# A change to a kernel

A Trainium2 kernel in raw Bass. Each change is traced through the code before it is run; then its result is given, and at the end why.

## The inputs

From the reference program:

~~~python
D_MODEL = 1024
BATCH = 1
SEQ = 256
DEPTH = 1
HEAD_DIM = 64
W_BR = D_MODEL // 2
N_BRANCH = 3
H_A = W_BR // HEAD_DIM
MOBA_BLOCK = 256
MOBA_TOPK = 3
MOBA_QCHUNK = 32
DIL_PAIRS = ((128, 1), (512, 4), (2048, 16))
N_DIL = len(DIL_PAIRS)
H_B = W_BR // HEAD_DIM
DIL_QCHUNK = 64
H_C = W_BR // HEAD_DIM
KV_C = 2
SWA_WINDOW = 128
N_BUCKETS = 32
REL_MAX_DIST = 2048
H_TOT = H_A + N_DIL * H_B + H_C
OFF_A = 0
OFF_B = H_A
OFF_C = H_A + N_DIL * H_B
EPS = 1e-6
NEG_INF = -1e30
SPLIT_SIZES = ([W_BR] * 4
               + [N_DIL * W_BR] * 3 + [W_BR]
               + [W_BR, KV_C * HEAD_DIM, KV_C * HEAD_DIM, W_BR]
               + [N_BRANCH * D_MODEL])
C_IN = int(sum(SPLIT_SIZES))
SPLIT_POINTS = [int(v) for v in np.cumsum(SPLIT_SIZES)[:-1]]
D_MIX = D_MODEL
ATTN_HEADS = (D_MIX // 2) // HEAD_DIM
ATTN_DIM = ATTN_HEADS * HEAD_DIM
CONV_DIM = D_MIX - ATTN_DIM
CONV_K = 3
IDX_HEADS = 8
IDX_DIM = 64
IDX_SCALE = (IDX_DIM ** -0.5) * (IDX_HEADS ** -0.5)
def setup_inputs(seed=0):
    out = dict(first_inputs(seed))
    for name, value in second_inputs(seed + 1).items():
        if name != "x":
            out[name + "_2"] = value
    return out
def setup_inputs(seed=0):
    import zlib
    import numpy as np
    out = dict(_drawn_inputs(seed))
    spreads = {}
    factors = {'ln_g': 3.984,
     'qk_g': 5.259,
     'sinks': 56.136,
     'norm1_g_2': 8.825,
     'q_norm_g_2': 64.0,
     'k_norm_g_2': 64.0,
     'kidx_norm_g_2': 48.888,
     'norm2_g_2': 8.0,
     'w_router_2': 3.931,
     'router_bias_2': 8.0,
     'w1_2': 3.971,
     'w3_2': 3.718,
     'w2_2': 3.7,
     'ws1_2': 3.541,
     'ws3_2': 3.36,
     'ws2_2': 3.353}
    for name, (base, spread) in spreads.items():
        noise = np.random.default_rng([zlib.crc32(name.encode()), seed]).standard_normal(out[name].shape)
        drawn = base * np.exp(spread * noise) if base else spread * noise
        out[name] = __import__('jax').numpy.asarray(drawn.astype(out[name].dtype))
    for name, factor in factors.items():
        out[name] = (out[name] * factor).astype(out[name].dtype)
    return out
~~~

## The kernel

This version passes the check below. Parts that the changes do not touch are left out, as marked.

~~~python
import math
import numpy as np
import concourse.bass as bass
# ... lines 4 to 9 stand in the diff
AX = mybir.AxisListType
P = 128
TOK = 256
NT = TOK // P
DM = 1024
KT = DM // P
HD = 64
W_BR = 512
WK = W_BR // P
# ... lines 19 to 21 left out
N_EXP = 64
ED = 256
FT = ED // P
TOP_KEYS = 64
SCALE = HD ** -0.5
IDX_SCALE = (64 ** -0.5) * (8 ** -0.5)
ROUTED = 2.5
NREL = 383
# ... lines 30 to 36 stand in the diff
    + [("k", 3584 + 512 * g, 512, 4 + 4 * g) for g in range(3)]
    + [("v", 5120 + 512 * g, 512, 512 + 512 * g) for g in range(3)]
    + [("silu", 6656, 512, 1)]
    + [("q", 7168, 512, 16), ("kv", 7680, 256, 16), ("silu", 7936, 512, 2)]
# ... lines 41 to 139 left out
RING = 3
# ... lines 141 to 152 left out
    JOBS.append(_key)
BANKED = [it for it in SCHEDULE if it[0] in ("proj", "branch", "out1", "proj2", "out2")]
USE = {it: n for n, it in enumerate(BANKED)}
HEADS = [it[1] for it in SCHEDULE if it[0] == "score"]
# ... lines 157 to 163 stand in the diff
        TURNS.append(_it)
    if _it[0] == "turn_branch":
        TURNS += [_it + (t,) for t in range(NT)]
    if _it[0] in ("turn_merged", "norm", "start"):
# ... lines 168 to 172 left out
TURN = {it: n for n, it in enumerate(TURNS)}
NORMED = [it for it in BANKED if (it[0] == "proj" and CHUNKS[it[1]][0] in ("q", "k", "kv"))
          or (it[0] == "proj2" and CHUNKS2[it[1]][0] in ("q2", "k2", "kiwi"))]
NTH_NORM = {it: n for n, it in enumerate(NORMED)}
GATED = [it for it in BANKED if it[0] == "proj" and CHUNKS[it[1]][0] in ("silu", "gate")]
NTH_GATE = {it: n for n, it in enumerate(GATED)}
# ... lines 179 to 185 stand in the diff
        def sb(name, shape, dt=F32, stack=ctx):
            return stack.enter_context(nc.sbuf_tensor(name, shape, dt))
        sems = {}
        def S(name):
            if name not in sems:
                sems[name] = ctx.enter_context(nc.semaphore(name))
# ... lines 192 to 198 stand in the diff
        ones = sb("ones", [P, P])
        x = sb("x", [P, NT, DM])
        xT = sb("xT", [P, KT, TOK])
        ln_g = sb("ln_g_cols", [P, 3, KT])
        qk_g = sb("qk_g_cols", [P, 6])
        q_scale = sb("q_scale", [P, 3])
        g2 = sb("g2", [P, 3, HD])
# ... lines 206 to 208 left out
        gate_bc = sb("gate_bc", [P, 2, DM])
        mod = sb("mod_cols", [P, 4, KT])
        ada_acc = sb("ada_acc", [P, 2, CH])
        sq = sb("squares", [P, CH])
# ... lines 213 to 215 left out
        L = sb("logits", [P, 2, 3, 386])
        PT = sb("probsT", [P, 2, 3, 384])
# ... lines 218 to 223 left out
        qn = sb("qn", [P, 2, CH])
        first = ExitStack()
        tabT = sb("tabT", [32, 40], F32, first)
        bias = sb("bias", [P, BIAS_SLOTS, 256], F32, first)
        qT = sb("qT", [P, N_QP, TOK], F32, first)
        kT = sb("kT", [P, N_KP, TOK], F32, first)
        V = sb("V", [P, NT, V_COLS], F32, first)
        O = sb("O", [P, 3, NT, W_BR], F32, first)
        OT = sb("OT", [P, WK, TOK], F32, first)
        G = sb("G", [P, NT, 3 * DM], F32, first)
        egate = sb("egate", [P, CH], F32, first)
# ... lines 235 to 284 stand in the diff
            if kind == "k8":
                return slot.rearrange("p (k n) -> p k n", k=KT)
            if kind == "k4":
                return slot.rearrange("p (k n) -> p k n", k=WK)
# ... lines 289 to 292 left out
            if kind == "up":
                return slot.rearrange("p (m k n) -> p m k n", m=2, k=KT)
            return slot[:, 0:FT * DM].rearrange("p (f n) -> p f n", f=FT)
# ... lines 296 to 299 left out
        def _(sp):
            d_rows = "(p k) n -> p k n"
            def load(j):
                kind, arg = JOBS[j][0], JOBS[j][1:]
                done = S(f"ring_loaded_{j % RING}")
                if j >= RING:
                    last = LAST_STEP[j - RING]
                    if last[0] == "ada":
                        sp.wait_ge(S("ada_summed"), last[1] + 1)
                    else:
                        sp.wait_ge(S("bank_full"), USE[last] + 1)
                if kind == "w_in":
                    _, c0, w, _ = CHUNKS[arg[0]]
                    src = a["w_in"][0].rearrange(d_rows, k=KT)[:, :, c0:c0 + w]
                    sp.dma_start(view(j, "kv" if w == 256 else "k8"), src).then_inc(done, 16)
                elif kind == "w_in_2":
                    _, c0, w, _ = CHUNKS2[arg[0]]
                    src = a["w_in_2"][0].rearrange(d_rows, k=KT)[:, :, c0:c0 + w]
                    sp.dma_start(view(j, "kiwi" if w == 72 else "k8"), src).then_inc(done, 16)
                elif kind == "w_ada":
                    src = a["w_ada_2"][0].rearrange(d_rows, k=KT)[:, :, CH * arg[0]:CH * arg[0] + CH]
                    sp.dma_start(view(j, "k8"), src).then_inc(done, 16)
                elif kind == "w_branch":
                    src = a["w_branch"][0, arg[0]].rearrange("(k p) n -> p k n", p=P)
                    sp.dma_start(view(j, "k4"), src).then_inc(done, 16)
                elif kind == "w_out":
                    src = a["w_out"][0].rearrange("(k p) n -> p k n", p=P)[:, :, CH * arg[0]:CH * arg[0] + CH]
                    sp.dma_start(view(j, "k8"), src).then_inc(done, 16)
                elif kind == "w_out_2":
                    src = a["w_out_2"][0].rearrange("(k p) n -> p k n", p=P)[:, :, CH * arg[0]:CH * arg[0] + CH]
                    sp.dma_start(view(j, "k8"), src).then_inc(done, 16)
                elif kind == "shared_up":
                    for m, name in enumerate(("ws1_2", "ws3_2")):
                        sp.dma_start(view(j, "up")[:, m], a[name][0].rearrange(d_rows, k=KT)).then_inc(done, 16)
                else:
                    sp.dma_start(view(j, "down"), a["ws2_2"][0].rearrange("(p f) n -> p f n", f=FT))\
                      .then_inc(done, 16)
            at = 0
            for it in SCHEDULE:
                if it[0] == "start":
                    for t in range(NT):
                        sp.dma_start(x[:, t, :], a["x"][0, t * P:(t + 1) * P, :]).then_inc(S(f"x_loaded_{t}"), 16)
                if it[0] == "score" and it[1] < 24:
                    for g, (_, _, _, _, row) in enumerate(units_of(it[1])):
                        u = UNIT[it[1], g]
                        if u == 0:
                            sp.wait_ge(S("rel_ready"), 1)
                            sp.dma_start(rel_dram, relrow).then_inc(S("rel_stored"), 16)
                            sp.wait_ge(S("rel_stored"), 16)
                        if u >= BIAS_SLOTS:
                            sp.wait_ge(S("logits"), u - BIAS_SLOTS + 1)
                        src = bass.AP(rel_dram.tensor, row * NREL_PAD, [[1, P], [1, 2 * P]])
                        sp.dma_start(bias[:, u % BIAS_SLOTS, :], src).then_inc(S(f"bias_loaded_{u % BIAS_SLOTS}"), 16)
                if it[0] in WEIGHTS_OF and (WEIGHTS_OF[it[0]], it[1]) == JOBS[at]:
                    load(at)
# ... lines 355 to 383 stand in the diff
                sp.dma_start(out[0, t * P:(t + 1) * P, :], x[:, t, :]).then_inc(S("out_stored"), 16)
            sp.wait_ge(S("out_stored"), 16 * NT)
        @block.gpsimd
        def _(gp):
            gp.memset(half_neg[:, :], -0.5).then_inc(S("half_neg_set"), 1)
            gp.memset(ones[:, :], 1.0).then_inc(S("ones_set"), 1)
            small = S("small_loaded")
            gp.dma_start(consts[:, :], a["c_square"]).then_inc(S("consts_loaded"), 16)
# ... lines 392 to 394 left out
            for i, name in enumerate(("ln_g", "norm1_g_2", "norm2_g_2")):
# ... lines 396 to 398 left out
            for h in range(2):
                gp.dma_start(qk_g[HD * h:HD * h + HD, :], a["qk_g"][0].rearrange("g d -> d g")).then_inc(small, 16)
            gp.dma_start(sinks[:, :], a["sinks"].to_broadcast([P, 8])).then_inc(small, 16)
            for i, name in enumerate(("q_norm_g_2", "k_norm_g_2", "kidx_norm_g_2")):
                gp.dma_start(g2[:, i, :], a[name].to_broadcast([P, HD])).then_inc(small, 16)
            for i, s in enumerate((2, 5)):
                gp.dma_start(gate_bc[:, i, :], a["b_ada_2"][0:1, s * DM:(s + 1) * DM].to_broadcast([P, DM])).then_inc(small, 16)
            gp.wait_ge(S("half_neg_set"), 1)
            def inverse_root(width, count, ready, nth, done):
                gp.wait_ge(S(ready), nth)
# ... lines 409 to 412 left out
                gp.tensor_tensor(rstd[:, 0:width], msum[:, 0:width], half_neg[:, 0:width], ALU.pow)\
                  .then_inc(S(done), 1)
            inverse_root.n = 0
            nx = 0
            for it in SCHEDULE:
# ... lines 418 to 424 left out
                if it[0] == "out1" and it[1:] == (1, 1):
                    gp.wait_ge(S("bank_free"), USE[it] + 1)
                    late = S("late_loaded")
                    gp.dma_start(pos_i[:, :], a["positions_2"][0].rearrange("(t p) -> p t", p=P)).then_inc(late, 16)
                    for j in range(3):
                        gp.dma_start(conv_w[:, j, :], a["conv_w_2"][0, j].rearrange("(k p) -> p k", p=P)).then_inc(late, 16)
                    gp.dma_start(w_router[:, :, :], a["w_router_2"][0].rearrange("(p k) n -> p k n", k=KT)).then_inc(late, 16)
                    gp.dma_start(rbias[:, :], a["router_bias_2"].to_broadcast([P, N_EXP])).then_inc(late, 16)
        @block.scalar
        def _(act):
# ... lines 435 to 441 left out
            for it in SCHEDULE:
# ... lines 443 to 471 left out
                if it[0] == "turn":
# ... lines 473 to 476 left out
                    src = turn_b[:, :].rearrange("p (b n) -> p b n", b=4)
                    if kind == "q":
                        br = 0 if dst < 4 else (1 if dst < 16 else 2)
                        act.wait_ge(S("q_scale_ready"), 2)
                        act.activation(qT[:, dst:dst + 4, t * P:(t + 1) * P], src, ACT.Copy,
                                       scale=q_scale[:, br:br + 1]).then_inc(S("turn_free"), 1)
# ... lines 483 to 505 left out
                if it[0] == "turn2":
                    for g in range(4):
                        for t in range(NT):
                            act.wait_ge(S("turned"), TURN[it + (g, t)] + 1)
                            nb = 4 if g < 3 else 1
                            act.activation(T2[:, 4 * g:4 * g + nb, t * P:(t + 1) * P],
                                           turn_b[:, 0:P * nb].rearrange("p (b n) -> p b n", b=nb), ACT.Copy,
                                           scale=SCALE if g == 0 else 1.0).then_inc(S("turn_free"), 1)
                if it[0] == "rope":
                    act.wait_ge(S("angles_ready"), 1)
                    act.activation(trig[:, :, :, :], ang[:, :, :, :], ACT.Sin).then_inc(S("trig_ready"), 1)
                if it[0] == "index":
# ... lines 518 to 522 left out
                    act.activation(relu[:, h % 2, :], score_b[h % 2][:, 0:384], ACT.Relu).then_inc(S("relu_done"), 1)
# ... lines 524 to 534 left out
                if it[0] == "flip":
# ... lines 536 to 538 left out
                    for g in range(ng):
                        u = UNIT[n, g]
                        act.wait_ge(S("flipped"), u + 1)
                        if i >= 2:
                            act.wait_ge(S("value_product"), 2 * (i - 1))
                        act.activation(PT[:, i % 2, g, :], flip_b[u % 2][:, 0:384], ACT.Copy).then_inc(S("probsT"), 1)
# ... lines 545 to 562 stand in the diff
            def x_scale(t):
                nonlocal n_scaled
                dve.wait_ge(S("x_rstd"), n_scaled + 1)
                dve.tensor_scalar(xn, x[:, t, :], rstd[:, 0:1], None, ALU.mult).then_inc(S("x_scaled"), 1)
                n_scaled += 1
            def bc(ap2, n):
                return ap2.unsqueeze(2).to_broadcast([ap2.shape[0], ap2.shape[1], n])
            n_gt = 0
            n_idx = 0
            for it in SCHEDULE:
                kind0 = it[0]
                if kind0 in ("start", "norm"):
# ... lines 575 to 582 left out
                    for t in range(NT):
                        x_scale(t)
                        for q in range(2):
                            dve.wait_ge(S("turned"), TURN[it + (t, q)] + 1)
                            src = turn_b[:, :].rearrange("p (b n) -> p b n", b=4)
                            if kind0 == "start":
                                dve.tensor_tensor(xT[:, 4 * q:4 * q + 4, t * P:(t + 1) * P], src,
                                                  bc(ln_g[:, 0, 4 * q:4 * q + 4], P), ALU.mult).then_inc(S("turn_free"), 1)
# ... lines 591 to 598 left out
                if kind0 == "start":
                    dve.wait_ge(S("c_exp"), 1)
                    dve.tensor_scalar(c_col[:, 1, :], c_col[:, 1, :], 1.0, None, ALU.add).then_inc(S("c_step"), 1)
# ... lines 602 to 819 left out
                    def chain(ins):
                        nonlocal k
                        ins.then_inc(step, 1)
                        k += 1
                        dve.wait_ge(step, k)
# ... lines 825 to 857 left out
                if kind0 == "index":
# ... lines 859 to 861 left out
                    for t, (lo, w) in enumerate(((0, P), (P, 2 * P))):
                        o = score[:, lo:lo + w]
                        r = relu[:, h % 2, lo:lo + w]
                        done = S("index_half" if t == 0 else "index_added")
# ... lines 866 to 871 left out
                if kind0 == "topk":
                    step = S("topk_step")
                    k = 0
                    def chain(ins):
                        nonlocal k
                        ins.then_inc(step, 1)
                        k += 1
                        dve.wait_ge(step, k)
# ... lines 880 to 894 left out
                if kind0 == "router":
                    step = S("router_step")
                    k = 0
                    def chain(ins):
                        nonlocal k
                        ins.then_inc(step, 1)
                        k += 1
                        dve.wait_ge(step, k)
# ... lines 903 to 906 left out
                    dve.scalar_tensor_tensor(out=rarg[:, 1], in0=rarg[:, 0], scalar=2.0, in1=z, op0=ALU.mult,
                                             op1=ALU.subtract)\
                       .then_inc(S("router_args"), 1)
                    dve.wait_ge(S("router_exp"), 1)
                    chain(dve.tensor_scalar(rexp[:, 1], rexp[:, 1], 1.0, None, ALU.add))
                    chain(dve.reciprocal(rexp[:, 1], rexp[:, 1]))
                    chain(dve.tensor_tensor(sig[:, :, :], rexp[:, 0], rexp[:, 1], ALU.mult))
                    chain(dve.tensor_tensor(sel[:, :, :], sig[:, :, :],
                                            rbias[:, :].unsqueeze(1).to_broadcast([P, NT, N_EXP]), ALU.add))
                    for t in range(NT):
                        chain(dve.max(top8[:, t, :], sel[:, t, :]))
                        chain(dve.match_replace(out=sel[:, t, :], in_to_replace=top8[:, t, :], in_values=sel[:, t, :],
                                                imm_value=TAKEN))
                    chain(dve.tensor_scalar(sel[:, :, :], sel[:, :, :], TAKEN / 2, None, ALU.is_lt))
# ... lines 921 to 959 stand in the diff
                    tmp = qn[:, hf, :]
                    o = x[:, t, hf * CH:hf * CH + CH]
                    dve.tensor_tensor(tmp, acc_b[2 * t + hf][:, :], gate_bc[:, 1, hf * CH:hf * CH + CH], ALU.mult)\
                       .then_inc(S("final_step"), 1)
                    dve.wait_ge(S("final_step"), 2 * t + hf + 1)
                    dve.tensor_tensor(o, o, tmp, ALU.add).then_inc(S("out_ready"), 1)
        @block.tensor
        def _(pe):
# ... lines 968 to 974 left out
            for it in SCHEDULE:
# ... lines 976 to 979 left out
                if kind0 in ("start", "norm"):
                    base = {("start",): 0, ("norm", 0): NT, ("norm", 1): 2 * NT}[it]
                    for t in range(NT):
                        pe.wait_ge(S("x_scaled"), base + t + 1)
                        for q in range(2):
                            turn_bank(TURN[it + (t, q)])
                            for b in range(4):
                                k = 4 * q + b
                                mm = pe.transpose(turn_b[:, b * P:(b + 1) * P], xn[:, k:DM:KT], ident)
                            mm.then_inc(S("turned"), 1)
# ... lines 990 to 993 left out
                if kind0 == "proj":
# ... lines 995 to 1004 left out
                    for k in range(KT):
                        mm = pe.matmul(ps[:, 0:w], xT[:, k, t * P:(t + 1) * P], wv[:, k, :], start=(k == 0), stop=(k == KT - 1))
                    mm.then_inc(S("bank_full"), 1)
                if kind0 == "proj2":
# ... lines 1009 to 1018 left out
                    if kind in ("xc", "cg", "bg"):
                        for q in range(2):
                            ct = 2 * t + q
                            for k in range(KT):
                                mm = pe.matmul(ps[:, q * TOK:(q + 1) * TOK], wv[:, k, ct * P:(ct + 1) * P], xT[:, k, :],
                                               start=(k == 0), stop=(k == KT - 1))
                    else:
                        for k in range(KT):
                            mm = pe.matmul(ps[:, 0:w], xT[:, k, t * P:(t + 1) * P], wv[:, k, :], start=(k == 0), stop=(k == KT - 1))
                    mm.then_inc(S("bank_full"), 1)
                if kind0 in ("branch", "out1", "out2"):
                    n = USE[it]
                    ps = use_bank(n)
                    if kind0 == "branch":
                        _, i, hf, t = it
# ... lines 1034 to 1135 left out
                if kind0 == "flip":
                    n = it[1]
                    i = HEADS.index(n)
                    for g in range(len(units_of(n)) if n < 24 else 1):
# ... lines 1140 to 1143 left out
                        for b, lo in enumerate((0, P + 1, 2 * P + 1)):
                            mm = pe.transpose(flip_b[u % 2][:, b * P:(b + 1) * P], L[:, i % 2, g, lo:lo + P], ident)
                        mm.then_inc(S("flipped"), 1)
                if kind0 == "value":
# ... lines 1148 to 1160 left out
                    for t in range(NT):
                        o = value_b[:, 128 * (i % 2) + 64 * t:128 * (i % 2) + 64 * t + 64]
                        parts = [(g, kb) for g in range(ng) for kb in range(t + 1)]
                        for z, (g, kb) in enumerate(parts):
# ... lines 1165 to 1167 left out
                            mm = pe.matmul(o, PT[:, i % 2, g, lo:lo + P], v, start=(z == 0), stop=(z == len(parts) - 1))
                        mm.then_inc(S("value_product"), 1)
                if kind0 == "router":
                    pe.wait_ge(S("turn_free"), TURN["norm", 1, 1, 1] + 1)
                    pe.wait_ge(S("late_loaded"), 16 * N_LATE)
                    for t in range(NT):
                        for k in range(KT):
                            mm = pe.matmul(turn_b[:, N_EXP * t:N_EXP * t + N_EXP], xT[:, k, t * P:(t + 1) * P], w_router[:, k, :],
                                           start=(k == 0), stop=(k == KT - 1))
                    mm.then_inc(S("router_product"), 1)
            def up(w1, w3, f):
                for m, w in enumerate((w1, w3)):
                    for k in range(KT):
                        mm = pe.matmul(up_b[f][:, m * TOK:(m + 1) * TOK], w[:, k, f:ED:FT], xT[:, k, :],
                                       start=(k == 0), stop=(k == KT - 1))
                mm.then_inc(S(f"up_{f}"), 1)
            def down(w2, f, first_of_all):
                for t in range(NT):
                    for hf in range(2):
                        mm = pe.matmul(acc_b[2 * t + hf][:, :], hT[:, f, t * P:(t + 1) * P], w2[:, f, hf * CH:hf * CH + CH],
                                       start=first_of_all, stop=False, skip_group_check=True)
                return mm
            j = JOB["shared_up",]
            job_ready(pe, j)
            pe.wait_ge(S("probsT"), len(UNITS))
            wv = view(j, "up")
            for f in range(FT):
# ... lines 1195 to 1236 stand in the diff
    large = np.minimum(16 + (ratio * np.float32(16)).astype(np.int32), 31)
    return np.where(dist < 16, dist, large)
def shape_constants():
    sq = np.zeros((P, C_N), np.float32)
    p = np.arange(P)[:, None]
# ... lines 1242 to 1250 stand in the diff
    for row in range(40):
        ok = dist >= 0
        if 8 <= row < 32:
# ... lines 1254 to 1257 left out
        mask[row] = np.where(ok, 0.0, NEG)
    return {"c_square": sq, "c_hot": hot, "c_mask": mask}
# ... lines 1260 to 1269 left out
    for name, value in given.items():
# ... lines 1271 to 1277 left out
~~~

## The check

Each version is built for the chip and then run in the instruction-level simulator with its race detector on. The run must end, and the outputs must be finite and agree with the reference within bounds. A version can fail by a data race, a semaphore race, a deadlock, NaN or inf, wrong values, a read of memory that it has not written, or a refusal by the build. The simulator fills memory that was never written with NaN and refuses most reads of bytes that still belong to an earlier tile.

## Change 1, to the kernel above

~~~diff
--- before.py
+++ after.py
@@ -4,6 +4,7 @@
 from concourse import mybir
 from contextlib import ExitStack
 F32 = mybir.dt.float32
+F32R = mybir.dt.float32r
 I32 = mybir.dt.int32
 ALU = mybir.AluOpType
 ACT = mybir.ActivationFunctionType
@@ -30,7 +31,9 @@
 NREL_PAD = 384
 CH = 512
 N_ADA = 6 * DM // CH
-C_ID, C_CAUS, C_FREQ, C_TRI, C_IOTA, C_COL, C_N = 0, 128, 384, 392, 456, 520, 521
+C_ID, C_CAUS, C_FREQ, C_TRI, C_IOTA, C_THR_ROW = 0, 128, 384, 392, 520, 648
+C_COL, C_EXP, C_THR, C_N = 776, 777, 778, 779
+FAR = 1000.0
 CHUNKS = (
     [("q", 0, 512, 0), ("k", 512, 512, 0), ("v", 1024, 512, 0), ("silu", 1536, 512, 0)]
     + [("q", 2048 + 512 * g, 512, 4 + 4 * g) for g in range(3)]
@@ -157,7 +160,7 @@
 UNITS = [(n, g) for n in HEADS for g in range(len(units_of(n)) if n < 24 else 1)]
 UNIT = {ng: u for u, ng in enumerate(UNITS)}
 N_BIAS = sum(n < 24 for n, _ in UNITS)
-BIAS_SLOTS = 6
+BIAS_SLOTS = 5
 TURNS = []
 for _it in SCHEDULE:
     if _it[0] == "turn":
@@ -179,7 +182,8 @@
 ESLOTS = 3
 N_SMALL = 16
 N_LATE = 6
-ELOADS = 4
+NV = 2 * N_EXP
+MAX_WORK = N_EXP + TOK * 8 // (P + 1)
 def build(nc, a, out):
     ctx = ExitStack()
     with ctx:
@@ -192,7 +196,8 @@
             return sems[name]
         ctx.enter_context(nc.allow_non_contiguous_dma(reason="small vectors onto partitions"))
         rel_dram = nc.dram_tensor("rel_rows", (40, NREL_PAD), F32, kind="Internal").ap()
-        gate_dram = nc.dram_tensor("expert_gates", (N_EXP, TOK), F32, kind="Internal").ap()
+        place_rows = nc.dram_tensor("place_rows", (NV, TOK), F32, kind="Internal").ap()
+        place_cols = nc.dram_tensor("place_cols", (P, NV, 2 * NT), F32, kind="Internal").ap()
         ring = sb("ring", [P, RING, 4096])
         consts = sb("consts", [P, C_N])
         ident = consts[:, C_ID:C_ID + P]
@@ -235,50 +240,66 @@
         sinks = sb("sinks", [P, 8], F32, first)
         first.close()
         second = ExitStack()
-        pos_i = sb("pos_i", [P, NT], I32, second)
-        pos = sb("pos", [P, NT], F32, second)
-        ang = sb("ang", [P, NT, 2, 8], F32, second)
-        turns_f = sb("turns_f", [P, NT, 2, 8], F32, second)
-        turns_i = sb("turns_i", [P, NT, 2, 8], I32, second)
-        wrap = sb("wrap", [P, NT, 2, 8], F32, second)
-        trig = sb("trig", [P, NT, 2, 8], F32, second)
-        R = sb("rows2", [P, NT, 26, HD], F32, second)
-        rt = sb("rope_tmp", [P, 4, 25, 8], F32, second)
-        wi = sb("wi", [P, NT, 8], F32, second)
-        V2 = sb("V2", [P, NT, CH], F32, second)
-        T2 = sb("T2", [P, 13, TOK], F32, second)
-        relu = sb("relu", [P, 2, 384], F32, second)
-        score = sb("score", [P, 384], F32, second)
-        top8 = sb("top8", [P, 2, 8], F32, second)
-        selmask = sb("selmask", [P, 384], F32, second)
-        xcT = sb("xcT", [P, WK, TOK], F32, second)
-        uT = sb("uT", [P, WK, TOK + 2], F32, second)
-        cv = sb("cv", [P, TOK], F32, second)
-        conv_w = sb("conv_w_cols", [P, 3, WK], F32, second)
-        O2 = sb("O2", [P, NT, W_BR], F32, second)
-        mixT = sb("mixT", [P, KT, TOK], F32, second)
         w_router = sb("w_router", [P, KT, N_EXP], F32, second)
         rbias = sb("router_bias", [P, N_EXP], F32, second)
-        sig = sb("sig", [P, NT, N_EXP], F32, second)
         rarg = sb("rarg", [P, 2, NT, N_EXP], F32, second)
         rexp = sb("rexp", [P, 2, NT, N_EXP], F32, second)
+        sig = sb("sig", [P, NT, N_EXP], F32, second)
         sel = sb("sel", [P, NT, N_EXP], F32, second)
+        taken = sb("taken", [P, NT, NV], F32, second)
+        ranks = sb("ranks", [P, NT, NV], F32, second)
+        pcol = sb("pcol", [P, NV, 2 * NT], F32, second)
+        prow = sb("prow", [NV, TOK], F32, second)
         gsum = sb("gsum", [P, NT], F32, second)
-        gT = sb("gT", [N_EXP, TOK], F32, second)
-        used = sb("used", [N_EXP, 1], F32, second)
-        place = sb("place", [N_EXP, 1], F32, second)
-        order = sb("order", [N_EXP, N_EXP], F32, second)
-        elist = sb("elist", [1, N_EXP + 1 + ESLOTS], I32, second)
-        hT = sb("hT", [P, FT, TOK], F32, second)
-        hs = sb("hs", [P, FT, TOK], F32, second)
-        gb = sb("gate_rows", [P, ESLOTS, TOK], F32, second)
-        own = sb("expert_w", [P, 6144], F32, second)
+        used = sb("used", [NV, 1], F32, second)
+        place = sb("place", [NV, 1], F32, second)
+        order = sb("order", [NV, NV], F32, second)
+        top8 = sb("top8", [P, 2, 8], F32, second)
+        work = sb("work", [1, 1 + 2 * NV], I32, second)
+        mixer = ExitStack()
+        pos_i = sb("pos_i", [P, NT], I32, mixer)
+        conv_w = sb("conv_w_cols", [P, 3, WK], F32, mixer)
+        pos = sb("pos", [P, NT], F32, mixer)
+        ang = sb("ang", [P, NT, 2, 8], F32, mixer)
+        turns_f = sb("turns_f", [P, NT, 2, 8], F32, mixer)
+        turns_i = sb("turns_i", [P, NT, 2, 8], I32, mixer)
+        wrap = sb("wrap", [P, NT, 2, 8], F32, mixer)
+        trig = sb("trig", [P, NT, 2, 8], F32, mixer)
+        R = sb("rows2", [P, NT, 26, HD], F32, mixer)
+        rt = sb("rope_tmp", [P, 4, 25, 8], F32, mixer)
+        wi = sb("wi", [P, NT, 8], F32, mixer)
+        V2 = sb("V2", [P, NT, CH], F32, mixer)
+        T2 = sb("T2", [P, 13, TOK], F32, mixer)
+        relu = sb("relu", [P, 2, 384], F32, mixer)
+        score = sb("score", [P, 384], F32, mixer)
+        selmask = sb("selmask", [P, 384], F32, mixer)
+        xcT = sb("xcT", [P, WK, TOK], F32, mixer)
+        uT = sb("uT", [P, WK, TOK + 2], F32, mixer)
+        cv = sb("cv", [P, TOK], F32, mixer)
+        O2 = sb("O2", [P, NT, W_BR], F32, mixer)
+        mixT = sb("mixT", [P, KT, TOK], F32, mixer)
+        mixer.close()
+        moe = ExitStack()
+        hs = sb("hs", [P, FT, TOK], F32, moe)
+        hT = sb("hT", [P, FT, TOK], F32, moe)
+        x_hi = sb("x_hi", [P, NT, KT, P], F32R, moe)
+        x_lo = sb("x_lo", [P, NT, KT, P], F32R, moe)
+        xe = sb("x_block", [P, KT, P], F32, moe)
+        col3 = sb("block_cols", [P, ESLOTS, 2 * NT], F32, moe)
+        row3 = sb("block_rows", [P, ESLOTS, TOK], F32, moe)
+        pick = sb("pick", [P, ESLOTS, NT, P], F32R, moe)
+        put = sb("put", [P, ESLOTS, TOK], F32R, moe)
+        gcol = sb("block_gates", [P, 1], F32, moe)
+        y_hi = sb("y_hi", [P, DM], F32R, moe)
+        y_lo = sb("y_lo", [P, DM], F32R, moe)
+        own = sb("expert_w", [P, 6144], F32, moe)
+        moe.close()
+        second.close()
         flat = ring[:, :, :].rearrange("p r n -> p (r n)")
         ew = [own[:, :], flat[:, 0:6144], flat[:, 6144:12288]]
-        second.close()
         bank = [ctx.enter_context(nc.psum_tensor(f"bank{i}", [P, 512], F32)) for i in range(8)]
         proj_b, score_b, flip_b, value_b, turn_b = bank[0:2], bank[2:4], bank[4:6], bank[6], bank[7]
-        acc_b, up_b = bank[0:4], bank[4:6]
+        acc_b, up_b, y_b = bank[0:4], bank[4:6], bank[6:8]
         block = ctx.enter_context(nc.Block())
         def view(j, kind):
             slot = ring[:, j % RING, :]
@@ -355,29 +376,37 @@
                     at += 1
             for j in range(at, len(JOBS)):
                 load(j)
-            sp.wait_ge(S("gT_ready"), 1)
-            sp.dma_start(gate_dram, gT[:, :]).then_inc(S("gates_stored"), 16)
-            sp.wait_ge(S("gates_stored"), 16)
-            sp.wait_ge(S("elist_ready"), 2)
-            n_used = sp.value_load(elist[0:1, 0:1], min_val=0, max_val=N_EXP)
+            sp.wait_ge(S("rows_turned"), 1)
+            sp.dma_start(place_rows, prow[:, :]).then_inc(S("places_stored"), 16)
+            sp.dma_start(place_cols, pcol[:, :, :]).then_inc(S("places_stored"), 16)
+            sp.wait_ge(S("places_stored"), 32)
+            sp.wait_ge(S("work_ready"), 2)
+            n_work = sp.value_load(work[0:1, 0:1], min_val=0, max_val=MAX_WORK)
+            def load_block(i, r):
+                v = sp.value_load(work[0:1, bass.ds(i + 1 + NV, 1)], min_val=0, max_val=NV - 1)
+                done = S(f"block_loaded_{r}")
+                sp.dma_start(col3[:, r, :].unsqueeze(1), place_cols[:, bass.ds(v, 1), :]).then_inc(done, 16)
+                sp.dma_start(row3[:, r, :], place_rows[bass.ds(v, 1), :].to_broadcast([P, TOK])).then_inc(done, 16)
             def load_expert(i, r):
-                e = sp.value_load(elist[0:1, bass.ds(i + 1, 1)], min_val=0, max_val=N_EXP - 1)
-                done = S(f"expert_loaded_{r}")
+                e = sp.value_load(work[0:1, bass.ds(i + 1, 1)], min_val=0, max_val=N_EXP - 1)
                 for m, name in enumerate(("w1_2", "w3_2")):
                     src = a[name][0].rearrange("e (p k) n -> p e (k n)", k=KT)[:, bass.ds(e, 1), :]
-                    sp.dma_start(ew[r][:, 2048 * m:2048 * m + 2048].unsqueeze(1), src).then_inc(done, 16)
+                    sp.dma_start(ew[r][:, 2048 * m:2048 * m + 2048].unsqueeze(1), src).then_inc(S(f"up_loaded_{r}"), 16)
                 src = a["w2_2"][0].rearrange("e (p f) n -> p e (f n)", f=FT)[:, bass.ds(e, 1), :]
-                sp.dma_start(ew[r][:, 4096:6144].unsqueeze(1), src).then_inc(done, 16)
-                sp.dma_start(gb[:, r, :], gate_dram[bass.ds(e, 1), :].to_broadcast([P, TOK])).then_inc(done, 16)
+                sp.dma_start(ew[r][:, 4096:6144].unsqueeze(1), src).then_inc(S(f"down_loaded_{r}"), 16)
             for r in range(ESLOTS):
                 if r == 1:
                     sp.wait_ge(S("shared_done"), 1)
-                with sp.If(n_used > r):
+                with sp.If(n_work > r - 1):
+                    load_block(r, r)
+                with sp.If(n_work > r):
                     load_expert(r, r)
-            with sp.Fori(1, -(-N_EXP // ESLOTS)) as m:
+            with sp.Fori(1, -(-MAX_WORK // ESLOTS)) as m:
                 for r in range(ESLOTS):
-                    with sp.If(n_used > m * ESLOTS + r):
-                        sp.wait_ge(S("expert_done"), (m - 1) * ESLOTS + r + 1)
+                    with sp.If(n_work > m * ESLOTS + r - 1):
+                        sp.wait_ge(S("block_done"), (m - 1) * ESLOTS + r + 1)
+                        load_block(m * ESLOTS + r, r)
+                    with sp.If(n_work > m * ESLOTS + r):
                         load_expert(m * ESLOTS + r, r)
             for t in range(NT):
                 sp.wait_ge(S("out_ready"), 2 * t + 2)
@@ -545,18 +574,38 @@
                 if it[0] == "router":
                     act.wait_ge(S("router_args"), 2)
                     act.activation(rexp[:, :, :, :], rarg[:, :, :, :], ACT.Exp).then_inc(S("router_exp"), 1)
-            def silu_part(f, wait_on, value):
-                act.wait_ge(wait_on, value)
+            for k in range(KT // 2):
+                for t in range(NT):
+                    n = 2 * k + t
+                    act.wait_ge(S("h2_turned"), n + 1)
+                    act.activation(x_hi[:, t, 2 * k:2 * k + 2, :],
+                                   y_b[t][:, 0:2 * P].rearrange("p (b n) -> p b n", b=2), ACT.Copy)\
+                       .then_inc(S("x_hi_ready"), 1)
+            for f in range(FT):
+                act.wait_ge(S(f"up_{f}"), 1)
                 act.activation(hs[:, f, :], up_b[f][:, 0:TOK], ACT.Silu).then_inc(S(f"silu_{f}"), 1)
-            for f in range(FT):
-                silu_part(f, S(f"up_{f}"), 1)
-            act.wait_ge(S("elist_ready"), 2)
-            n_used = act.value_load(elist[0:1, 0:1], min_val=0, max_val=N_EXP)
-            with act.Fori(0, N_EXP) as i:
-                with act.If(n_used > i):
+            def copy_block(nth, q):
+                act.wait_ge(S(f"gathered_{q}"), nth)
+                act.activation(xe[:, 4 * q:4 * q + 4, :], up_b[q][:, :].rearrange("p (b n) -> p b n", b=4), ACT.Copy)\
+                   .then_inc(S(f"block_ready_{q}"), 1)
+            for q in range(2):
+                copy_block(1, q)
+            act.wait_ge(S("work_ready"), 2)
+            n_work = act.value_load(work[0:1, 0:1], min_val=0, max_val=MAX_WORK)
+            with act.Fori(0, MAX_WORK) as i:
+                with act.If(n_work > i):
                     for f in range(FT):
                         act.wait_ge(S(f"h_ready_{f}"), i + 1)
-                        silu_part(f, S(f"up_{f}"), i + 2)
+                        act.wait_ge(S(f"up_{f}"), i + 2)
+                        if f == 0:
+                            act.wait_ge(S("gates_gathered"), i + 1)
+                        act.activation(hs[:, f, 0:P], up_b[f][:, 0:P], ACT.Silu).then_inc(S(f"silu_{f}"), 1)
+                    copy_block(i + 2, 0)
+                    for hf in range(2):
+                        act.wait_ge(S(f"down_{hf}"), i + 1)
+                        act.activation(y_hi[:, hf * CH:(hf + 1) * CH], y_b[hf][:, :], ACT.Copy, scale=gcol[:, 0:1])\
+                           .then_inc(S(f"y_hi_{hf}"), 1)
+                    copy_block(i + 2, 1)
         @block.vector
         def _(dve):
             n_scaled = 0
@@ -921,39 +970,74 @@
                     chain(dve.tensor_tensor(sig[:, :, :], sig[:, :, :], sel[:, :, :], ALU.mult))
                     chain(dve.tensor_reduce(gsum[:, :], sig[:, :, :], AX.X, ALU.add))
                     chain(dve.reciprocal(gsum[:, :], gsum[:, :]))
-                    for t in range(NT):
-                        ins = dve.tensor_scalar(sig[:, t, :], sig[:, t, :], gsum[:, t:t + 1], ROUTED, ALU.mult, ALU.mult)
-                        ins.then_inc(S("gates_ready"), 1)
-                    dve.wait_ge(S("gates_turned"), 1)
-                    dve.tensor_copy(gT[:, :], bank[6][0:N_EXP, 0:TOK]).then_inc(S("gT_ready"), 1)
-                    dve.wait_ge(S("gT_ready"), 1)
-                    chain(dve.tensor_reduce(used[:, :], gT[:, :], AX.X, ALU.max))
-                    dve.tensor_scalar(used[:, :], used[:, :], 0.0, None, ALU.is_gt).then_inc(S("used_ready"), 1)
+                    for j in range(2):
+                        ins = dve.tensor_copy(taken[:, :, N_EXP * j:N_EXP * j + N_EXP], sel[:, :, :])
+                        ins.then_inc(S("taken_ready"), 1)
+                    for t in range(NT):
+                        for j in range(2):
+                            chain(dve.tensor_scalar(pcol[:, N_EXP * j:N_EXP * j + N_EXP, NT + t], sig[:, t, :],
+                                                    gsum[:, t:t + 1], ROUTED, ALU.mult, ALU.mult))
+                    dve.wait_ge(S("ranked"), 1)
+                    counted = y_b[0][:, 2 * NV:2 * NV + 1]
+                    dve.tensor_scalar(used[:, :], counted, consts[:, C_THR:C_THR + 1], None, ALU.is_gt)\
+                       .then_inc(S("used_ready"), 1)
+                    for t in range(NT):
+                        chain(dve.tensor_tensor(ranks[:, t, :], y_b[0][:, NV * t:NV * t + NV],
+                                                consts[:, C_THR_ROW:C_THR_ROW + NV], ALU.subtract))
+                        chain(dve.tensor_tensor(ranks[:, t, :], ranks[:, t, :], taken[:, t, :], ALU.mult))
+                        dve.tensor_scalar(ranks[:, t, :], ranks[:, t, :], -FAR, None, ALU.add)\
+                           .then_inc(S("ranks_ready"), 1)
                     dve.wait_ge(S("places_counted"), 1)
-                    chain(dve.tensor_copy(place[:, :], bank[7][0:N_EXP, 0:1]))
+                    chain(dve.tensor_copy(place[:, :], y_b[1][:, 0:1]))
                     dve.wait_ge(S("used_ready"), 1)
-                    dve.tensor_scalar(order[:, :], consts[0:N_EXP, C_IOTA:C_IOTA + N_EXP], place[:, 0:1],
+                    dve.tensor_scalar(order[:, :], consts[:, C_IOTA:C_IOTA + NV], place[:, 0:1],
                                       used[:, 0:1], ALU.is_equal, ALU.mult).then_inc(S("order_ready"), 1)
+                    dve.wait_ge(S("ranks_ready"), NT)
+                    for t in range(NT):
+                        chain(dve.tensor_copy(pcol[:, :, t], ranks[:, t, :]))
+                    dve.wait_ge(S("ranks_turned"), 1)
+                    dve.tensor_copy(prow[:, :], y_b[0][:, 0:TOK]).then_inc(S("rows_turned"), 1)
                     dve.wait_ge(S("list_product"), 1)
-                    dve.tensor_copy(elist[0:1, 1:N_EXP + 1], bank[6][0:1, 0:N_EXP]).then_inc(S("elist_ready"), 1)
-                    dve.tensor_copy(elist[0:1, 0:1], bank[6][0:1, N_EXP:N_EXP + 1])\
-                       .then_inc(S("elist_ready"), 1)
+                    dve.tensor_copy(work[0:1, 1:1 + 2 * NV], y_b[1][0:1, 0:2 * NV]).then_inc(S("work_ready"), 1)
+                    dve.tensor_copy(work[0:1, 0:1], y_b[1][0:1, 2 * NV:2 * NV + 1]).then_inc(S("work_ready"), 1)
+            for k in range(KT // 2):
+                for t in range(NT):
+                    n = 2 * k + t
+                    dve.wait_ge(S("x_hi_ready"), n + 1)
+                    sl = x_hi[:, t, 2 * k:2 * k + 2, :]
+                    dve.tensor_tensor(x_lo[:, t, 2 * k:2 * k + 2, :],
+                                      y_b[t][:, 0:2 * P].rearrange("p (b n) -> p b n", b=2), sl.bitcast(F32),
+                                      ALU.subtract).then_inc(S("x_lo_ready"), 1)
             for f in range(FT):
                 dve.wait_ge(S(f"silu_{f}"), 1)
                 dve.tensor_tensor(hT[:, f, :], hs[:, f, :], up_b[f][:, TOK:2 * TOK], ALU.mult).then_inc(S(f"h_ready_{f}"), 1)
-            dve.wait_ge(S("elist_ready"), 2)
-            n_used = dve.value_load(elist[0:1, 0:1], min_val=0, max_val=N_EXP)
-            with dve.Fori(0, -(-N_EXP // ESLOTS)) as m:
+            def make_picks(r, loads):
+                dve.wait_ge(S(f"block_loaded_{r}"), loads)
+                dve.tensor_tensor(pick[:, r], consts[:, C_IOTA:C_IOTA + P].unsqueeze(1).to_broadcast([P, NT, P]),
+                                  bc(col3[:, r, 0:NT], P), ALU.is_equal).then_inc(S("pick_ready"), 1)
+                dve.tensor_scalar(put[:, r, :], row3[:, r, :], consts[:, C_COL:C_COL + 1], None, ALU.is_equal)\
+                   .then_inc(S("put_ready"), 1)
+            make_picks(0, 32)
+            dve.wait_ge(S("work_ready"), 2)
+            n_work = dve.value_load(work[0:1, 0:1], min_val=0, max_val=MAX_WORK)
+            with dve.Fori(0, -(-MAX_WORK // ESLOTS)) as m:
                 for r in range(ESLOTS):
                     i = m * ESLOTS + r
-                    with dve.If(n_used > i):
-                        dve.wait_ge(S(f"expert_loaded_{r}"), 16 * ELOADS * (m + 1))
+                    with dve.If(n_work > i):
+                        make_picks((r + 1) % ESLOTS, 32 * (m + 1 + (r + 1) // ESLOTS))
+                        dve.wait_ge(S("up_0"), i + 2)
+                        dve.tensor_copy(gcol[:, :], up_b[0][:, 2 * P:2 * P + 1]).then_inc(S("gates_gathered"), 1)
                         for f in range(FT):
                             dve.wait_ge(S(f"silu_{f}"), i + 2)
-                            dve.tensor_tensor(hs[:, f, :], hs[:, f, :], gb[:, r, :], ALU.mult).then_inc(S(f"gated_{f}"), 1)
-                            dve.wait_ge(S(f"gated_{f}"), i + 1)
-                            dve.tensor_tensor(hT[:, f, :], hs[:, f, :], up_b[f][:, TOK:2 * TOK], ALU.mult)\
+                            dve.tensor_tensor(hT[:, f, 0:P], hs[:, f, 0:P], up_b[f][:, P:2 * P], ALU.mult)\
                                .then_inc(S(f"h_ready_{f}"), 1)
+                        dve.wait_ge(S("gates_gathered"), i + 1)
+                        for hf in range(2):
+                            dve.wait_ge(S(f"y_hi_{hf}"), i + 1)
+                            c = slice(hf * CH, (hf + 1) * CH)
+                            dve.scalar_tensor_tensor(out=y_lo[:, c], in0=y_b[hf][:, :], scalar=gcol[:, 0:1],
+                                                     in1=y_hi[:, c].bitcast(F32), op0=ALU.mult, op1=ALU.subtract)\
+                               .then_inc(S(f"y_lo_{hf}"), 1)
             dve.wait_ge(S("experts_summed"), 1)
             for t in range(NT):
                 for hf in range(2):
@@ -1195,42 +1279,95 @@
                 up(wv[:, 0], wv[:, 1], f)
             pe.wait_ge(S("bank_free"), len(BANKED))
             pe.wait_ge(S("logits"), len(UNITS))
-            pe.wait_ge(S("gates_ready"), NT)
+            pe.wait_ge(S("taken_ready"), 2)
             pe.wait_ge(S("valued"), 64)
+            tri = consts[:, C_TRI:C_TRI + P]
+            pe.matmul(y_b[0][:, 0:NV], tri, taken[:, 0, :], start=True, stop=True)
+            pe.matmul(y_b[0][:, NV:2 * NV], ones[:, :], taken[:, 0, :], start=True, stop=False)
+            pe.matmul(y_b[0][:, NV:2 * NV], tri, taken[:, 1, :], start=False, stop=True)
             for t in range(NT):
-                mm = pe.transpose(bank[6][0:N_EXP, t * P:(t + 1) * P], sig[:, t, :], ident)
-            mm.then_inc(S("gates_turned"), 1)
+                mm = pe.matmul(y_b[0][:, 2 * NV:2 * NV + 1], taken[:, t, :], ones[:, 0:1], start=(t == 0), stop=(t == 1))
+            mm.then_inc(S("ranked"), 1)
             pe.wait_ge(S("used_ready"), 1)
             pe.wait_ge(S("router_exp"), 1)
-            pe.matmul(bank[7][0:N_EXP, 0:1], consts[0:N_EXP, C_TRI:C_TRI + N_EXP], used[:, :], start=True, stop=True)\
-              .then_inc(S("places_counted"), 1)
+            pe.matmul(y_b[1][:, 0:1], tri, used[:, :], start=True, stop=True).then_inc(S("places_counted"), 1)
+            pe.wait_ge(S("ranks_ready"), NT)
+            for t in range(NT):
+                mm = pe.transpose(y_b[0][:, t * P:(t + 1) * P], ranks[:, t, :], ident)
+            mm.then_inc(S("ranks_turned"), 1)
             pe.wait_ge(S("order_ready"), 1)
-            pe.matmul(bank[6][0:1, 0:N_EXP], consts[0:N_EXP, C_COL:C_COL + 1], order[:, :], start=True, stop=True)
-            pe.matmul(bank[6][0:1, N_EXP:N_EXP + 1], used[:, :], ones[0:N_EXP, 0:1], start=True, stop=True)\
+            pe.matmul(y_b[1][0:1, 0:NV], consts[:, C_EXP:C_EXP + 1], order[:, :], start=True, stop=True)
+            pe.matmul(y_b[1][0:1, NV:2 * NV], consts[:, C_COL:C_COL + 1], order[:, :], start=True, stop=True)
+            pe.matmul(y_b[1][0:1, 2 * NV:2 * NV + 1], used[:, :], ones[:, 0:1], start=True, stop=True)\
               .then_inc(S("list_product"), 1)
+            pe.wait_ge(S("work_ready"), 2)
+            for k in range(KT // 2):
+                for t in range(NT):
+                    if k >= 1:
+                        pe.wait_ge(S("x_lo_ready"), 2 * (k - 1) + t + 1)
+                    for b in range(2):
+                        mm = pe.transpose(y_b[t][:, b * P:(b + 1) * P], xT[:, 2 * k + b, t * P:(t + 1) * P], ident)
+                    mm.then_inc(S("h2_turned"), 1)
             j = JOB["shared_down",]
             job_ready(pe, j)
             for f in range(FT):
                 pe.wait_ge(S(f"h_ready_{f}"), 1)
                 mm = down(view(j, "down"), f, f == 0)
             mm.then_inc(S("shared_done"), 1)
-            pe.wait_ge(S("elist_ready"), 2)
-            n_used = pe.value_load(elist[0:1, 0:1], min_val=0, max_val=N_EXP)
-            with pe.Fori(0, -(-N_EXP // ESLOTS)) as m:
+            def gather(r, q):
+                for b in range(4):
+                    for z, part in enumerate((x_hi, x_lo)):
+                        for t in range(NT):
+                            mm = pe.matmul(up_b[q][:, b * P:(b + 1) * P], part[:, t, 4 * q + b, :], pick[:, r, t, :],
+                                           start=(z == 0 and t == 0), stop=(z == 1 and t == 1))
+                mm.then_inc(S(f"gathered_{q}"), 1)
+            pe.wait_ge(S("x_lo_ready"), KT)
+            pe.wait_ge(S("pick_ready"), 1)
+            for q in range(2):
+                gather(0, q)
+            n_work = pe.value_load(work[0:1, 0:1], min_val=0, max_val=MAX_WORK)
+            with pe.Fori(0, -(-MAX_WORK // ESLOTS)) as m:
                 for r in range(ESLOTS):
                     i = m * ESLOTS + r
-                    with pe.If(n_used > i):
-                        pe.wait_ge(S(f"expert_loaded_{r}"), 16 * ELOADS * (m + 1))
+                    nxt = (r + 1) % ESLOTS
+                    with pe.If(n_work > i):
                         w1 = ew[r][:, 0:2048].rearrange("p (k n) -> p k n", k=KT)
                         w3 = ew[r][:, 2048:4096].rearrange("p (k n) -> p k n", k=KT)
                         w2 = ew[r][:, 4096:6144].rearrange("p (f n) -> p f n", f=FT)
+                        pe.wait_ge(S("block_ready_0"), i + 1)
+                        for t in range(NT):
+                            pe.matmul(up_b[0][:, 2 * P:2 * P + 1], pick[:, r, t, :].bitcast(F32),
+                                      col3[:, r, NT + t:NT + t + 1], start=(t == 0), stop=(t == 1))
+                        pe.wait_ge(S(f"up_loaded_{r}"), 32 * (m + 1))
+                        pe.wait_ge(S("block_ready_1"), i + 1)
                         for f in range(FT):
-                            up(w1, w3, f)
-                        for f in range(FT):
-                            pe.wait_ge(S(f"h_ready_{f}"), i + 2)
-                            mm = down(w2, f, False)
-                        mm.then_inc(S("expert_done"), 1)
-            pe.matmul(bank[6][0:1, 0:1], ones[:, 0:1], ones[:, 0:1], start=True, stop=True).then_inc(S("experts_summed"), 1)
+                            for b, w in enumerate((w1, w3)):
+                                for k in range(KT):
+                                    mm = pe.matmul(up_b[f][:, b * P:(b + 1) * P], w[:, k, f:ED:FT], xe[:, k, :],
+                                                   start=(k == 0), stop=(k == KT - 1))
+                            mm.then_inc(S(f"up_{f}"), 1)
+                        pe.wait_ge(S("pick_ready"), i + 2)
+                        pe.wait_ge(S("h_ready_0"), i + 2)
+                        pe.wait_ge(S("gates_gathered"), i + 1)
+                        gather(nxt, 0)
+                        pe.wait_ge(S(f"down_loaded_{r}"), 16 * (m + 1))
+                        pe.wait_ge(S("h_ready_1"), i + 2)
+                        for hf in range(2):
+                            for f in range(FT):
+                                mm = pe.matmul(y_b[hf][:, :], hT[:, f, 0:P], w2[:, f, hf * CH:hf * CH + CH],
+                                               start=(f == 0), stop=(f == FT - 1))
+                            mm.then_inc(S(f"down_{hf}"), 1)
+                        gather(nxt, 1)
+                        pe.wait_ge(S("put_ready"), i + 1)
+                        for hf in range(2):
+                            pe.wait_ge(S(f"y_lo_{hf}"), i + 1)
+                            for t in range(NT):
+                                for part in (y_hi, y_lo):
+                                    mm = pe.matmul(acc_b[2 * t + hf][:, :], put[:, r, t * P:(t + 1) * P],
+                                                   part[:, hf * CH:hf * CH + CH], start=False, stop=False,
+                                                   skip_group_check=True)
+                        mm.then_inc(S("block_done"), 1)
+            pe.matmul(y_b[0][0:1, 0:1], ones[:, 0:1], ones[:, 0:1], start=True, stop=True).then_inc(S("experts_summed"), 1)
 def rel_bucket(dist):
     dist = np.maximum(dist, 0)
     ratio = (np.log(np.maximum(dist, 1).astype(np.float32) / np.float32(16)) / np.float32(math.log(2048 / 16)))
@@ -1242,9 +1379,12 @@
     sq[:, C_ID:C_ID + P] = np.eye(P)
     sq[:, C_CAUS:C_CAUS + 2 * P] = np.where(P + p - np.arange(2 * P)[None, :] >= 0, 0.0, NEG)
     sq[:, C_FREQ:C_FREQ + 8] = (np.float32(500000.0) ** (-np.arange(8, dtype=np.float32) / np.float32(8)))[None, :]
-    sq[:N_EXP, C_TRI:C_TRI + N_EXP] = np.arange(N_EXP)[:, None] < np.arange(N_EXP)[None, :]
-    sq[:, C_IOTA:C_IOTA + N_EXP] = np.arange(N_EXP)[None, :]
+    sq[:, C_TRI:C_TRI + P] = p < np.arange(P)[None, :]
+    sq[:, C_IOTA:C_IOTA + P] = np.arange(P)[None, :]
+    sq[:, C_THR_ROW:C_THR_ROW + NV] = P * (np.arange(NV)[None, :] // N_EXP) - FAR
     sq[:, C_COL] = np.arange(P)
+    sq[:, C_EXP] = np.arange(P) % N_EXP
+    sq[:, C_THR] = P * (np.arange(P) // N_EXP)
     dist = np.arange(NREL_PAD) - 127
     hot = (np.arange(32)[:, None] == rel_bucket(dist)[None, :]).astype(np.float32)
     mask = np.zeros((40, NREL_PAD), np.float32)
~~~

### Trace

1. Inventory, in diff order.
- Constants: F32R is added, `C_TRI`/`C_IOTA` grow to 128 columns, `C_THR_ROW`, `C_EXP`, `C_THR` and `FAR` are new, and C_N goes from 521 to 779. `BIAS_SLOTS` goes 6 to 5. `NV`=128, `MAX_WORK`=64+2048//129=79.
- DRAM: `place_rows`, `place_cols`. SBUF: `second` splits into a kept part, `mixer`, and `moe` over `mixer`. PSUM: `y_b` is banks 6 and 7.
- SP: stores the places, then `load_block`, `load_expert`; semaphores `block_loaded_r`, `up_loaded_r`, `down_loaded_r`, `block_done`.
- ACT: `x_hi`, `copy_block`, silu, `y_hi`. DVE: ranks, `work`, `x_lo`, `make_picks`, `gcol`, `y_lo`. PE: rank matmuls, h2 transposes, `gather`, up, down, put.
- Host constants follow.

2. Space. The first phase: tabT 160, bias 5120, qT 20480, kT 18432, V 17408, O 12288, OT 4096, G 24576, egate 2048, sinks 32, in all 104640 if `N_QP`=20, `N_KP`=18, `V_COLS`=2176. The kept part of `second` is 12116, `mixer` 62368, `moe` 66612, so at most 78728. The first phase sets the peak. It loses 1024 bytes while consts gain 258*4=1032: net 8 bytes. Printed base buffers sum to 107104, so the printed peak is 211744 of about 212800. Other base buffers are in left-out lines; the total cannot be formed, and only 8 bytes of movement is printed.

3. Five bias slots: can SP stall on itself? At unit u it waits `logits` ≥ u-4, that is, unit u-5 done. A head has at most 3 units, so unit u-5 belongs to an earlier head whose loads SP already issued. No cycle. The bias waits on the consumer side are left out.

4. Overlays. `w_router`, `rbias`, `pos_i`, `conv_w` move inside the old first region; gpsimd loads them after `bank_free` of out1 (1,1), past every first-phase read shown. `moe` overwrites `mixer`: the first `moe` writes are SP loads after `work_ready`, and `x_hi` after `h2_turned`, which PE raises after `work_ready`. The router follows the second norm, hence out2 and `mixT`. `taken`, `pcol`, `work`, `top8` are in the kept part.

5. Ranks in bank 6. PE waits `taken_ready` 2 and `valued` 64, then fills columns 0:128, 128:256 and 256: 1028 bytes. `tri[p',p]`=p'<p gives the count of earlier tokens; tile 1 adds ones×taken0. Groups open and close one after another, so clearing bits harms none. `used` = count > 128*(j//64): right for first and second blocks. Rank: (rank-128h+1000)*taken-1000 gives a slot number or -1000; all exact.

6. Bank order here. Places go to bank 7 after `used_ready` and `router_exp`; DVE meanwhile reads bank 6. Transposes into bank 6 wait `ranks_ready` 2, both reads done. The list goes to bank 7 after `order_ready`, which follows the read of `place`; DVE may then be reading bank 6 for `prow`. Different banks throughout. `work` is copied after `list_product`, and h2 transposes wait `work_ready` 2, behind `prow` on DVE.

7. Same-engine reads on DVE: the Trainium skill's VectorE page says the drain does not make a read-after-write safe. `used` is guarded by `used_ready`, `ranks` by chain and by `ranks_ready` NT, `place` by chain, `gcol` by `dve.wait_ge(S("gates_gathered"), i + 1)`. `pcol` writes are chained before `rows_turned`.

8. h2 split. n=2k+t runs 0..7. PE k=0 writes y_b[0], y_b[1]; at k=1,t=0 it waits `x_lo_ready` 1; at k=3,t=1 it waits 6. ACT copies bank t, then DVE waits `x_hi_ready` n+1 for the same bank. `x_lo_ready` ends at 8 = KT. Is ACT ahead on the same bank? Its next read of it waits for PE's next transpose, which waits for DVE. No collision. `x_hi[:, t, k, :]` is token by feature, the form `gather` takes as stationary.

9. Operand types. `gather` pairs F32R with F32R; put with y likewise; the gate matmul bitcasts `pick` to F32 beside F32 `col3`. Writers declare F32R outputs and produce SBUF data; no PSUM output is narrow. Up and down stay F32. The skill gives no rule that refuses these. Does the split keep precision? hi plus a rounded residue restores x, and picks are 0 or 1.

10. SP slots. i=0: `n_work > -1`, block and expert loaded. i=1: after `shared_done`, needed because ew[1] is the ring. Block loads run to i=n_work, one beyond the experts; that entry of `work` is 0 and a dummy block v=0 is loaded. Index at most 80+1+128=209, below 257. Loop m=1..26 covers i up to 80; i=79 is loaded only if n_work=79. For i=4 (m=1,r=1), the wait is `block_done` ≥ 2: block 1 finished. Correct for `col3`, `row3` and `ew`.

11. DVE picks. In i=0: slot 1, wait 32*(0+1+0)=32. In i=2: slot 0, wait 32*(0+1+1)=64, block 3's two DMAs. SP issued those after `block_done` 1, so `pick`/`put` slot 0 is free. Last i=n_work-1 asks for block n_work, which SP loads. Only full sums of both DMAs are awaited; the DMA page warns that two DMAs in flight on one semaphore can fill each other's count.

12. Banks 4 and 5, i=0. Initial gathers follow `h_ready` 1 in shared down. ACT copies to `xe`, raising block_ready to 1. PE waits `block_ready_0` 1, writes column 256; then up waits `block_ready_1` 1. DVE waits `up_0` 2, reads the gate; could ACT read bank 4 together with DVE? Silu f=0 first waits `gates_gathered` i+1, and DVE's multiply waits `silu_0`. PE rewrites bank 4 only after `h_ready_0` 2, and bank 5 after `h_ready_1` 2.

13. Banks 6 and 7. Down writes y_b[0], then y_b[1]; ACT reads hf after `down_hf`, DVE after `y_hi_hf`. PE's next down comes after its own `y_lo_hf` waits. `y_hi`, `y_lo`, `gcol`, `hs`, `hT` are rewritten only behind a PE increment later in its order than their last reads.

14. Cycle? ACT after silu waits `gathered_0` 2; PE needs only picks, `h_ready_0` and gates, all available. Then `down_0`: needs `h_ready_1`, whose silu ACT already issued. `y_hi` precedes the wait on `gathered_1`, which PE raises before waiting `y_lo`. Next trip waits `block_ready_0` 2, met. It advances, also at a middle trip i=10 (up_0=12, gathered_0=12).

15. Put: partition index against row rank gives slot by token; `put_ready` i+1 matches. Unused slots carry zeros. Accumulation uses start=False after the shared down's start. The removed `gb`, `gT`, `elist`, `ELOADS`, `expert_done` have no printed reader left.

16. Weighing: nothing printed fails. The riskiest access is DVE's overwrite of `pick`/`put` slot (i+1)%3 while PE may be reading it; `sp.wait_ge(S("block_done"), (m - 1) * ESLOTS + r + 1)` before the load it waits for closes it. What remains open is the near-full SBUF and unseen builder checks on F32R. The forecast is a pass.

Verdict before the run: it passes the check (chance of passing: 80 in 100).

### Result

The version passed the check.

## Why change 1 passed

A near version failed with a data race:

~~~text
PsumBankConflict: PSUM bank conflict (core 0): Activation READ(bank4) and the earlier DVE READ(bank4) both use PSUM bank 4, partitions 0-31, and nothing orders them: the earlier instruction is DVE instruction #735 and engine Activation is only synchronized with DVE instructions through #731.
Prior Instruction I-2942 : DVE TensorCopy wait:S[up_0]>=R[DVE_tmp_2939] out=[dt.float32@block_gates_set:[[1, 128], [1, 1]]] in=[dt.float32@bank4_set+256:[[512, 128], [1, 1]]]  update:S[gates_gathered]++1
[cut]
~~~

From that version to this one:

~~~diff
--- before.py
+++ after.py
@@ -598,9 +598,10 @@
                         act.wait_ge(S(f"h_ready_{f}"), i + 1)
                         act.wait_ge(S(f"up_{f}"), i + 2)
+                        if f == 0:
+                            act.wait_ge(S("gates_gathered"), i + 1)
                         act.activation(hs[:, f, 0:P], up_b[f][:, 0:P], ACT.Silu).then_inc(S(f"silu_{f}"), 1)
                     copy_block(i + 2, 0)
                     for hf in range(2):
                         act.wait_ge(S(f"down_{hf}"), i + 1)
-                        act.wait_ge(S("gates_gathered"), i + 1)
                         act.activation(y_hi[:, hf * CH:(hf + 1) * CH], y_b[hf][:, :], ACT.Copy, scale=gcol[:, 0:1])\
                            .then_inc(S(f"y_hi_{hf}"), 1)
~~~

The weakest place was bank 4, partitions 0-31, in each expert trip. PE raises `up_0` after filling it. That one increment releases DVE's `dve.tensor_copy(gcol[:, :], up_b[0][:, 2 * P:2 * P + 1])` and ACT's silu of `up_b[0][:, 0:P]`. The columns are disjoint, but the Trainium skill's page "PSUM — Partial Sum Buffer" says two engines in one bank and quadrant collide, reads against reads included. The deciding line is `act.wait_ge(S("gates_gathered"), i + 1)` under `if f == 0:`, ahead of the silu.

The near version had that wait only before the `y_hi` activation. Its message names exactly this pair: an Activation read of bank4 and DVE's TensorCopy, which waits `up_0` and updates `gates_gathered`. ACT was synchronized only through DVE #731, while the copy is #735. The `h_ready_0` wait at i + 1 covers DVE's work only through its previous f = 0 multiply, and the `up_0` wait adds only the DVE work that PE itself had waited for, which does not include this copy.

Moved earlier in ACT's program, the wait still orders the `gcol` write before its use as `scale`. The f = 1 silu reads bank 5, which holds no gate. DVE's multiply on bank 4 waits `silu_0`, so it follows ACT's read. A chip run is not shown; by the page, the near version would risk `PSUM_COLLISION` there (not run).

The trace in hindsight. The forecast was right. Step 12 decided it: it asked whether ACT could read bank 4 together with DVE, and closed it with `gates_gathered` i+1. Step 16 ranked the `pick`/`put` slot as riskiest; that slot is closed by the line quoted there.

Step 10 says "Index at most 80+1+128=209". `load_block(i, r)` runs only under n_work > i - 1, and n_work is at most 79, so i is at most 79 and the index at most 79+1+128=208. The bound against 257 still holds.

Step 5 says that the rank formula gives "a slot number or -1000". That holds only for a token not taken or one whose rank lies in the block. A taken token of the other block gets 128 to 255 in the first block's column, or -128 to -1 in the second's. These match none of the slots 0 to 127, so the selection stays right.

Step 2's total and step 3's consumer side rested on left-out lines; step 9 on the absence of a rule. The pass settles that the build accepts the space and the F32R operands, and that the checker found no race in the bias slots.

To carry over. When one PE increment releases two engines that read the same PSUM bank and quadrant, even in disjoint columns, check that one of them waits for the other's read. A wait placed only before a later use of the copied value does not order the reads.
